# A change to a kernel

A Trainium2 kernel in raw Bass. Each change is traced through the code before it is run; then its result is given, and at the end why.

## The inputs

From the reference program:

~~~python
D_MODEL = 2048
BATCH = 1
SEQ = 256
DEPTH = 2
N_A_LAYERS = DEPTH // 2
N_B_LAYERS = DEPTH - N_A_LAYERS
HEAD_DIM = 128
ROT_DIM = HEAD_DIM // 4
ROPE_THETA = 500000.0
NORM_EPS = 1e-6
NEG_INF = -1e30
A_PATTERNS = ((128, 1), (512, 4), (2048, 16))
N_A_GROUPS = len(A_PATTERNS)
A_HEADS = 8
A_GROUP_WIDTH = A_HEADS * HEAD_DIM
A_QKV_WIDTH = N_A_GROUPS * 3 * A_GROUP_WIDTH
BAND_BLOCK = 128
B_HEADS = 8
B_QK_WIDTH = B_HEADS * 2 * HEAD_DIM
B_V_DIM = 2 * HEAD_DIM
B_V_WIDTH = B_HEADS * B_V_DIM
Q_BLOCK = 128
D_FF = 4 * D_MODEL
N_MOD = 6
kernel_name = "yoco_dilated_diffattn_adaln_trunk"
~~~

The reference program's inputs, by name, type and shape:

~~~text
x: float32 [1, 256, 2048]
c: float32 [1, 2048]
positions: int32 [1, 256]
ada_w: float32 [2, 2048, 12288]
ada_b: float32 [2, 12288]
norm_g: float32 [2, 2, 2048]
a_w_qkv: float32 [1, 2048, 9216]
a_q_gain: float32 [1, 3, 128]
a_k_gain: float32 [1, 3, 128]
a_w_o: float32 [1, 1024, 2048]
kv_ada_w: float32 [2048, 4096]
kv_ada_b: float32 [4096]
kv_norm_g: float32 [2048]
kv_w_k: float32 [2048, 2048]
kv_w_v: float32 [2048, 2048]
kv_k_gain: float32 [2, 128]
b_w_q: float32 [1, 2048, 2048]
b_q_gain: float32 [1, 2, 128]
b_lambda: float32 [1, 4, 128]
b_subln_g: float32 [1, 256]
b_w_o: float32 [1, 2048, 2048]
mlp_w1: float32 [2, 2048, 8192]
mlp_w2: float32 [2, 8192, 2048]
~~~

## The kernel

This version passes the check below. Parts that the changes do not touch are left out, as marked.

~~~python
import math
from contextlib import ExitStack
import numpy as np
import concourse.bass as bass
from concourse import mybir
P = 128
SEQ = 256
T = SEQ // P
D = 2048
KT = D // P
NC = 512
PK = 2
PIECES = KT // PK
SLOTS = 6
# ... lines 15 to 17 left out
GROUPS = 3
# ... lines 19 to 26 left out
MAPS = 4
# ... lines 28 to 46 left out
    def up(self, k=1):
        self.n += k
        return self.n
class Counts(dict):
    def __missing__(self, name):
        self[name] = Count()
        return self[name]
def cols(i, size):
    return slice(i * size, (i + 1) * size)
# ... lines 56 to 65 stand in the diff
ADA_GATE = after((1, 3, 5, 7), (0, 2, 4, 6), (0, 2, 4, 6))
ADA_FIRST = after((3, 5, 7), (0, 2, 5), (0, 2, 5, 7), (0, 2, 5), (0, 2, 4), first=3)
ADA_MLP = after(*[(0, 3, 5)] * 5, (0,), *[(0, 3, 5)] * 5, (0,), *[(0, 3, 5)] * 5, (0,),
                (0, 3, 5), (0, 3, 5), (0, 2, 5, 7), (0, 2, 5), (0, 2, 4))
ADA_Q = after((), (0, 5, 7), (0, 5, 7), (0, 5, 7), (0, 3, 6), (0, 5, 7), (0,))
ADA_V = after((7,), (5, 7), (0, 6), (5, 7), (0, 6), (5, 7), (0, 6), (5, 7), (2, 5, 7), (0, 2), first=2)
ADA_GATE_B = after((1, 3, 5, 7), (0, 2, 4, 6), (0, 2, 4, 6))
def trunk(nc, gate_rows, x_in, vecs_in, pos_in, gain_rot_in, gain_cols_in, subg_in, lamb_in, ada_in, bias_cols_in, w_in, out):
    ctx = ExitStack()
    with ctx:
        def sb(name, shape, dt=F32):
            return ctx.enter_context(nc.sbuf_tensor(name, shape, dt))
        sems = {}
        def sem(name):
            if name not in sems:
                sems[name] = ctx.enter_context(nc.semaphore(name))
            return sems[name]
        sb("pad", [P, 96])
        with nc.sbuf_tensor("w_lo", [P, SLOTS, PK * NC], F32R) as w_lo:
            pass
        w_raw = sb("w_raw", [P, SLOTS, PK * NC])
        w_hi = sb("w_hi", [P, SLOTS, PK * NC], F32R)
# ... lines 88 to 91 left out
        work = sb("work", [P, 2 * D])
        hT_hi = sb("hT_hi", [P, KT, T * P], F32R)
        hT_lo = sb("hT_lo", [P, KT, T * P], F32R)
# ... lines 95 to 146 left out
        sb("skip", [P, 112])
        with nc.sbuf_tensor("mid_hi", [P, KT, T * P], F32R) as mid_hi, \
                nc.sbuf_tensor("mid_lo", [P, KT, T * P], F32R) as mid_lo:
# ... lines 150 to 161 left out
        main = [[ctx.enter_context(nc.psum_tensor(f"main{p}{t}", [P, NC], F32)) for t in range(T)] for p in range(2)]
        tr = [ctx.enter_context(nc.psum_tensor(f"tr{b}", [P, NC], F32)) for b in range(2)]
        sc = ctx.enter_context(nc.psum_tensor("sc", [P, NC], F32))
        ov = ctx.enter_context(nc.psum_tensor("ov", [P, NC], F32))
        sta = st_a[:, :].rearrange("p (t n) -> p t n", t=T)
        stb = st_b[:, :].rearrange("p (t n) -> p t n", t=T)
        stx = st_x[:, :].rearrange("p (t n) -> p t n", t=T)
        gate_flat = gate[:, :, :].rearrange("p n c -> p (n c)")
        gate_parts = gate_rows.rearrange("g (k q r) -> g q k r", q=4, r=32)
        c_banks = [main[0][0], main[0][1], main[1][0], main[1][1]]
# ... lines 172 to 177 stand in the diff
        hi_done = sem("hi_done")
        lo_done = sem("lo_done")
        mm_done = sem("mm_done")
        ada_in = [sem(f"ada_in{s}") for s in range(ADA_SLOTS)]
        ada_start_in = [sem(f"ada_start_in{s}") for s in range(len(ada_start))]
        ada_used = sem("ada_used")
        c_ready, c_wide, c_spread = sem("c_ready"), sem("c_wide"), sem("c_spread")
        gate_col, gate_turn, gate_out, gate_in = sem("gate_col"), sem("gate_turn"), sem("gate_out"), sem("gate_in")
        read_out = [sem(f"read_out{p}") for p in range(2)]
        tr_free = [sem(f"tr_free{b}") for b in range(2)]
# ... lines 188 to 193 stand in the diff
        ov_full, ov_free = sem("ov_full"), sem("ov_free")
        rms_done, rstd_done, scaled, roped = sem("rms_done"), sem("rstd_done"), sem("scaled"), sem("roped")
        staged, staged_v = sem("staged"), sem("staged_v")
        tile_done, x_half, x_sq_last = sem("tile_done"), sem("x_half"), sem("x_sq_last")
        x_rms, x_rstd, x_done = sem("x_rms"), sem("x_rstd"), sem("x_done")
        relu_done = sem("relu_done")
        smx_done, p_done, mix_done = sem("smx_done"), sem("p_done"), sem("mix_done")
        sub_rms, den_inv = sem("sub_rms"), sem("den_inv")
        x_sq, x_sum = sem("x_sq"), sem("x_sum")
        seq_v, seq_a, seq_g = sem("seq_v"), sem("seq_a"), sem("seq_g")
        vec_in, bias_in, small_in, gain_in = sem("vec_in"), sem("bias_in"), sem("small_in"), sem("gain_in")
        x_in_done, stored = sem("x_in_done"), sem("stored")
        consts, trig, c_exp, gates_clear = sem("consts"), sem("trig"), sem("c_exp"), sem("gates_clear")
        eps_set, dist_done, residue_done = sem("eps_set"), sem("dist_done"), sem("residue_done")
        vec_done, lam_dot, lam_exp, trig_done = sem("vec_done"), sem("lam_dot"), sem("lam_exp"), sem("trig_done")
        block = ctx.enter_context(nc.Block())
        @block.sync
        def _(sp):
            n = Counts()
            def weight_piece():
                n["w"].up()
                s = (n["w"].n - 1) % SLOTS
                sp.wait_ge(mm_done, n["w"].n)
                sp.dma_start(w_raw[:, s, :], wv[n["w"].n - 1]).then_inc(raw_in[s], 16)
            def ada_piece():
                n["ada"].up()
                s = (n["ada"].n - 1) % ADA_SLOTS
                sp.wait_ge(ada_used, n["ada"].n)
                sp.dma_start(ada_raw[:, s, :], av[n["ada"].n - 1]).then_inc(ada_in[s], 16)
            def gate_write(g):
                sp.wait_ge(gate_turn, g + 1)
                for q in range(4):
                    sp.dma_start(gate_parts[g, q], gate_turned[32 * q:32 * q + KT, g, :]).then_inc(gate_out, 16)
# ... lines 227 to 231 left out
            def chunk(ch, pieces=PIECES, ada=(), then={}):
                for j in range(pieces):
                    weight_piece()
                    if (ch, j) in ada:
                        ada_piece()
                    if j in then:
                        then[j]()
            sp.dma_start(cols_in[0:96, :], vecs_in).then_inc(vec_in, 16)
            sp.dma_start(biasc[:, :, :], bias_cols_in).then_inc(bias_in, 16)
            sp.dma_start(xs[:, :, :], x_in.rearrange("(t p) d -> p t d", p=P)).then_inc(x_in_done, 16)
            def first_ada(i):
                s = i % len(ada_start)
                if i >= len(ada_start):
# ... lines 245 to 266 stand in the diff
            chunk(0)
            gate_steps = {3: {1: lambda: gate_write(1), 4: lambda: gate_read(1, 4)}}
            for ch in range(8):
                chunk(ch, ada=ADA_GATE + ADA_FIRST, then=gate_steps.get(ch, {}))
            for ch in range(8 + 8 + 7):
                chunk(ch, ada=ADA_MLP)
# ... lines 273 to 287 left out
            for c in range(3):
                sp.wait_ge(x_done, 4 + 16 + 4 + 12 + c + 1)
                sp.dma_start(rows[:, :, cols(c, NC)], xs[:, :, cols(c, NC)]).then_inc(stored, 16)
            for t in range(T):
                sp.wait_ge(*((x_half, 4), (x_done, 4 + 16 + 4 + 16))[t])
                sp.dma_start(rows[:, t, cols(3, NC)], xs[:, t, cols(3, NC)]).then_inc(stored, 16)
            sp.wait_ge(stored, 5 * 16)
        @block.tensor
        def _(pe):
            n = Counts()
            def claim_tr(b):
                n[f"tr{b}"].up()
                pe.wait_ge(tr_free[b], n[f"tr{b}"].n)
# ... lines 301 to 309 stand in the diff
                        ready(j)
                    pe.wait_ge(lo_done, n["w"].n)
                    for k in range(PK):
                        kt = PK * j + k
# ... lines 314 to 320 stand in the diff
                    last.then_inc(mm_done, 1)
                    for step in (side or {}).get(j, ()):
                        step()
            def piece(par, pairs, hi, lo, j, s, tiles):
                for k in range(PK):
                    kt, wc = PK * j + k, cols(k, NC)
                    for t in tiles:
                        acc_ps, tc = main[par][t], cols(t, P)
                        pe.matmul(acc_ps[:, :], hi[:, kt, tc], w_hi[:, s, wc], start=(kt == 0), stop=False)
                        pe.matmul(acc_ps[:, :], hi[:, kt, tc], w_lo[:, s, wc], start=False, stop=False)
                        last = pe.matmul(acc_ps[:, :], lo[:, kt, tc], w_hi[:, s, wc], start=False,
                                         stop=(kt == PK * pairs - 1))
                return last
            def next_piece():
                n["w"].up()
                pe.wait_ge(lo_done, n["w"].n)
                return (n["w"].n - 1) % SLOTS
            def unit(u):
                b = u % 2
                claim_tr(b)
                ready = (staged_v, staged)[b]
                pe.wait_ge(ready, n[("staged_v", "staged")[b]].up())
                for k in range(2 * PK):
                    last = pe.transpose(tr[b][:, cols(k, P)], stx[:, b, cols(k, P)], ident[:, :])
                last.then_inc(hT_full, 1)
            def gemm_leave(par, pairs, hi, lo, side=None, units=True):
                claim_main(par)
                for j in range(pairs - HOLD):
                    piece(par, pairs, hi, lo, j, next_piece(), range(T)).then_inc(mm_done, 1)
# ... lines 350 to 356 left out
                for j, s in held:
                    piece(par, pairs, hi, lo, j, s, (1,)).then_inc(mm_done, 1)
# ... lines 359 to 362 left out
            def gemm_arrive(par):
# ... lines 364 to 367 left out
                for j in range(HOLD):
                    held.append((j, next_piece()))
                    pe.wait_ge(hT_split, made + j + 1)
# ... lines 371 to 374 left out
                for j, s in held:
                    pe.wait_ge(hT_split, made + HOLD + j + 1)
                    piece(par, PIECES, hT_hi, hT_lo, j, s, (1,)).then_inc(mm_done, 1)
# ... lines 378 to 381 left out
                for j in range(HOLD, PIECES):
                    s = next_piece()
                    pe.wait_ge(hT_split, made + HOLD + j + 1)
                    piece(par, PIECES, hT_hi, hT_lo, j, s, range(T)).then_inc(mm_done, 1)
# ... lines 386 to 391 left out
            def build(pairs=PIECES, source=None, modulate=True, ahead=4, between=0):
                first, made, made_split = [n["tr0"].n, n["tr1"].n], [0], n["split"].n
# ... lines 394 to 405 left out
                def ready(j):
                    if modulate:
                        pe.wait_ge(hT_split, made_split + j + 1)
                    else:
                        late = between if j >= pairs - 2 else 0
                        pe.wait_ge(tr_free[j % 2], first[j % 2] + j // 2 + 2 + late)
# ... lines 412 to 421 left out
            def scores(m, q0=0):
                def step():
# ... lines 424 to 426 left out
                    pe.wait_ge(sc_free, n["sc"].up())
                    q, k = qT[:, q0 + m, :], kT[:, m, :]
                    pe.matmul(sc[:, 0:P], q[:, 0:P], k[:, 0:P], start=True, stop=True)
                    pe.matmul(sc[:, P:3 * P], q[:, P:2 * P], k[:, :], start=True, stop=True).then_inc(sc_full, 1)
                return step
            def p_transposes(i, m, ready, name):
                def step():
                    pe.wait_ge(ready, n[name].up())
# ... lines 435 to 446 left out
            def values_ready(par, back):
                pe.wait_ge(read_out[par], n[f"ro{par}"].n + 1 - back)
            def pv_pair(pair, par, back, later=(0, 0)):
                def step():
                    pe.wait_ge(ov_free, n["ov"].up())
# ... lines 452 to 457 left out
            def pv_head(h, back, later=0):
                def step():
                    pe.wait_ge(ov_free, n["ov"].up())
# ... lines 461 to 495 left out
            def first_two(pairs, early, side):
                order = [(c, j) for js in (range(early), range(early, pairs)) for c in range(2) for j in js]
                for i, (c, j) in enumerate(order):
# ... lines 499 to 503 left out
                    piece(c, pairs, hT_hi, hT_lo, j, s, range(T)).then_inc(mm_done, 1)
# ... lines 505 to 507 left out
            pe.sem_inc(mm_done, SLOTS)
# ... lines 509 to 512 left out
            def spread_c():
                for q in range(4):
                    for k in range(4):
                        last = pe.matmul(c_banks[q][:, cols(k, P)], c_act[:, 4 * q + k:4 * q + k + 1].to_broadcast([P, P]),
                                         ident[:, :], start=True, stop=True)
                    last.then_inc(c_wide, 1)
            def first_transposes(j):
                claim_tr(j % 2)
# ... lines 521 to 558 stand in the diff
                gemm(0, *h, side=also(scores_, qk))
                early = {}
                if last:
                    ahead = attn_a(1, 0)[0]
# ... lines 563 to 577 left out
            def mlp(final):
                gemm_arrive(0)
                def block(last=False):
                    first = [n["tr0"].n, n["tr1"].n]
                    def hidden(par):
                        def step():
                            pe.wait_ge(read_out[par], n[f"ro{par}"].n + 1)
# ... lines 585 to 590 left out
                    def mid_ready(j):
                        pe.wait_ge(tr_free[j % 2], first[j % 2] + j // 2 + 2)
# ... lines 593 to 612 left out
            gemm(0, *h, side=qk, ready=lambda j: pe.wait_ge(hT_split, kept_split + j + 1))
# ... lines 614 to 623 left out
            def head_done(j):
                def step():
                    pe.wait_ge(ov_free, n["ov"].n + j - 6)
# ... lines 627 to 630 left out
            pe.wait_ge(ov_free, n["ov"].n + 1)
# ... lines 632 to 634 left out
                                  8: [head_done(6)], 9: [head_done(7)]})
            gemm(0, *h)
            gemm_leave(1, *h)
            mlp(True)
# ... lines 639 to 644 stand in the diff
                act.wait_ge(raw_in[s], 16 * (fills + 1))
                act.activation(w_hi[:, s, :], w_raw[:, s, :], ACT.Copy).then_inc(hi_done, 1)
            def chunk(pieces, side=None):
                for j in range(pieces + 1):
                    for step in (side or {}).get(j, ()):
                        step()
                    if j < pieces:
                        split()
            def ended(back):
                act.wait_ge(mm_done, n["w"].n + SLOTS - back)
# ... lines 655 to 663 stand in the diff
                            square = places[t][:, m * P:(m + 1) * P] if places else st_b[:, i * P:(i + 1) * P]
                            last = act.activation(square, main[par][t][:, m * P:(m + 1) * P],
                                                  ACT.Square, accum_out=ssq[:, i:i + 1])
                    chained(last)
                    act.activation(rms[:, :], ssq[:, :], ACT.Sqrt, bias=eps_t[:, :], scale=1.0 / HD).then_inc(rms_done, 1)
                return step
            def qk_scale(par):
                def step():
                    act.wait_ge(rstd_done, n["rstd"].up())
                    act.wait_ge(qk_full, n["qk"].n)
                    for t in range(T):
                        for m in range(MAPS):
                            i = t * MAPS + m
                            last = act.activation(sta[:, t, m * P:(m + 1) * P], main[par][t][:, m * P:(m + 1) * P],
                                                  ACT.Copy, scale=rstd[:, i:i + 1])
                    last.then_inc(scaled, 1)
                    act.wait_ge(scaled, n["scaled"].up())
                    act.sem_inc(read_out[par], 1)
                return step
            def move_tile0(dst, first, kinds=1):
                def step():
                    n["qk"].up(2)
                    act.wait_ge(qk_full, n["qk"].n - 1)
                    source = tr[0][:, :].rearrange("p (m n) -> p m n", m=MAPS)
                    for c in range(kinds):
                        last = act.activation(dst[:, c::kinds, 0:P], source[:, c::kinds, :], ACT.Copy,
                                              scale=gain_cols[:, first + c:first + c + 1])
                    last.then_inc(tr_free[0], 1)
                return step
            def values(par, back=4):
                def step():
                    ended(back)
                    act.activation(vv[:, 0, :], main[par][0][:, :], ACT.Copy)
                    act.activation(vv[:, 1, :], main[par][1][:, :], ACT.Copy).then_inc(read_out[par], 1)
                return step
            def exps():
                def step():
                    act.wait_ge(smx_done, n["smx"].up())
                    act.activation(corr8[:, :], diff8[:, :], ACT.Exp)
                    for m in range(MAPS):
                        act.activation(sm[:, m, 0:P], sm[:, m, 0:P], ACT.Exp, bias=neg8[:, 2 * m:2 * m + 1],
                                       accum_out=d8[:, 2 * m:2 * m + 1])
                        act.activation(sm[:, m, P:3 * P], sm[:, m, P:3 * P], ACT.Exp, bias=neg8[:, 2 * m + 1:2 * m + 2],
                                       accum_out=d8[:, 2 * m + 1:2 * m + 2]).then_inc(p_done, 1)
                return step
# ... lines 709 to 717 left out
            def move_pt():
                n["pt"].up(2)
                act.wait_ge(pt_full, n["pt"].n - 1)
                act.activation(pT[:, 0, :], tr[0][:, 0:3 * P], ACT.Copy).then_inc(tr_free[0], 1)
            def sub_stats():
                act.wait_ge(ov_full, n["ov"].up())
# ... lines 724 to 739 left out
            def root():
                act.wait_ge(x_sum, n["xs"].up())
                act.activation(rmsx[:, :], sumx[:, :], ACT.Sqrt, bias=eps_t[:, :], scale=1.0 / D).then_inc(x_rms, 1)
            def first_values():
                ended(7)
                act.activation(vv[:, 0, :], sc[:, :], ACT.Copy).then_inc(sc_free, 1)
                act.activation(vv[:, 1, :], ov[:, :], ACT.Copy).then_inc(ov_free, 1)
            def dots(count):
                act.wait_ge(ada_used, ADA_SLOTS + count)
            def high(j, sections, first=False, back=4):
                bank = tr[j % 2]
                def step():
                    if j == 0 and not first:
                        ended(back)
                    n["hT"].up()
                    act.wait_ge(hT_full, n["hT"].n)
                    source = bank[:, :]
                    if sections:
# ... lines 758 to 764 stand in the diff
                            g_col, s_col = (modc[:, x, PK * j + k:PK * j + k + 1] for x in sections)
                            part = slice(k * T * P, (k + 1) * T * P)
                            last = act.activation(stb[:, j % 2, part], bank[:, part], ACT.Identity, bias=s_col,
                                                  scale=g_col)
                        last.then_inc(modulated, 1)
                        act.wait_ge(modulated, n["modulated"].up())
                        source = stb[:, j % 2, :]
                    act.activation(hT_hi[:, PK * j:PK * (j + 1), :].rearrange("p k n -> p (k n)"), source,
                                   ACT.Copy).then_inc(hi_part, 1)
                return step
            def kept_high(j, sections):
                def step():
# ... lines 777 to 779 left out
                    act.wait_ge(hT_split, n["modulated"].n - 1)
                    for k in range(PK):
                        kt = PK * j + k
# ... lines 783 to 785 left out
                    last.then_inc(modulated, 1)
                    act.wait_ge(modulated, n["modulated"].up())
                    act.activation(hT_hi[:, PK * j:PK * (j + 1), :].rearrange("p k n -> p (k n)"), stb[:, j % 2, :],
                                   ACT.Copy).then_inc(hi_part, 1)
# ... lines 790 to 802 left out
            def tile_root(t):
                def step():
                    ready = (x_half, x_done)[t]
                    act.wait_ge(ready, n[("half", "x")[t]].up())
# ... lines 807 to 812 left out
                    act.activation(rmsx[:, t:t + 1], ssx[:, t, 3:4], ACT.Sqrt, bias=partx[:, t:t + 1],
                                   scale=1.0 / D).then_inc(x_rms, 1)
                return step
            def high_unit(u, sections):
                t, quad = divmod(u, 2)
                def step():
# ... lines 819 to 821 left out
                    act.wait_ge(hT_split, n["modulated"].n - 2 * u + 2 * max(u - 1, 0))
                    for j in (2 * quad, 2 * quad + 1):
                        for k in range(PK):
                            part = cols(PK * (j % 2) + k, P)
# ... lines 826 to 828 left out
                        last.then_inc(modulated, 1)
                        act.wait_ge(modulated, n["modulated"].up())
                        act.activation(hT_hi[:, PK * j:PK * (j + 1), cols(t, P)],
                                       stb[:, u % 2, cols(j % 2, PK * P)].rearrange("p (k n) -> p k n", k=PK),
                                       ACT.Copy).then_inc(hi_part, 1)
# ... lines 834 to 857 left out
            for q in range(2):
                act.wait_ge(c_wide, q + 1)
                act.activation(c_row[:, cols(q, NC)], c_banks[q][:, :], ACT.Copy).then_inc(c_spread, 1)
            act.wait_ge(x_in_done, 16)
            for c in range(4):
# ... lines 863 to 874 stand in the diff
            def group(g, last):
# ... lines 876 to 886 stand in the diff
                    chunk(PIECES, {4: [values(1)], 8: [exps()]})
            for g in range(GROUPS):
                group(g, g == GROUPS - 1)
            heads = [high(j, None, back=SLOTS) for j in range(PIECES)]
            chunk(PIECES // 2, {3: heads[0:2], 4: [values(1), exps(), move_pt]})
# ... lines 892 to 894 left out
            def mlp(final, sections):
                chunk(PIECES, arrive([squares_of(2)], sections))
                def block(last=False):
                    def relu(par):
                        def step():
# ... lines 900 to 906 left out
                            last.then_inc(read_out[par], 1)
                        return step
                    def mid(c):
                        def step():
                            for kp in range(2):
                                act.wait_ge(mid_full, n["mid"].up())
                                kt = 4 * c + PK * kp
                                act.activation(mid_hi[:, kt:kt + PK, :],
                                               tr[kp][:, :].rearrange("p (k n) -> p k n", k=PK),
                                               ACT.Copy).then_inc(hi_part, 1)
# ... lines 917 to 951 left out
        def _(dve):
            n = Counts()
            def chained(ins):
                ins.then_inc(seq_v, 1)
                dve.wait_ge(seq_v, n["seq"].up())
            def split():
                n["w"].up()
                s = (n["w"].n - 1) % SLOTS
                dve.wait_ge(hi_done, n["w"].n)
                dve.tensor_tensor(w_lo[:, s, :], w_raw[:, s, :], w_hi[:, s, :].bitcast(F32),
                                  ALU.subtract).then_inc(lo_done, 1)
            def dot(piece, section, kt):
                out = gate_cols[:, section - GATE, kt:kt + 1] if section >= GATE else modc[:, section, kt:kt + 1]
                gain = vec[:, V_G + GAIN_OF[section], kt:kt + 1] if section in GAIN_OF else 1.0
                dve.tensor_tensor_reduce(piece, piece, c_row[:, :], gain, biasc[:, section, kt:kt + 1], ALU.mult, ALU.add,
                                         out).then_inc(ada_used, 1)
            def ada_piece():
                fills, s = divmod(n["landed"].n, ADA_SLOTS)
                i, kt = divmod(n["landed"].n, KT)
# ... lines 971 to 973 left out
                if SECTIONS[i] >= GATE and kt == KT - 1:
                    dve.wait_ge(ada_used, ADA_SLOTS + 2 * KT + n["landed"].n)
# ... lines 976 to 982 left out
            def chunk(ch, pieces, side=None, ada=()):
                for j in range(pieces + 1):
                    for step in (side or {}).get(j, ()):
                        step()
                    if j < pieces:
                        split()
                        if (ch, j) in ada:
                            ada_piece()
            def settled():
                chained(dve.memset(scratch[:, :], 0.0))
            def invert_rms():
                dve.wait_ge(rms_done, n["rms"].up())
                dve.reciprocal(rstd[:, :], rms[:, :]).then_inc(rstd_done, 1)
            def rope(first, kinds=1):
                def step():
                    dve.wait_ge(scaled, n["scaled"].up())
                    rotary = st_a[:, :].rearrange("p (m e) -> p m e", e=HD)[:, :, 0:ROT]
                    swapped = rotary.rearrange("p m (h e) -> p m h e", h=2)[:, :, ::-1, :]
                    by_kind = rotary.rearrange("p (m c) e -> p m c e", c=kinds)
                    gain = gain_rot[:, first:first + kinds, :].unsqueeze(1)
                    chained(dve.tensor_tensor(by_kind, by_kind,
                                              gain.to_broadcast([P, T * MAPS // kinds, kinds, ROT]), ALU.mult))
                    dve.tensor_tensor(rot[:, 0], rotary, cos8[:, :, :], ALU.mult)
                    chained(dve.tensor_tensor(rot[:, 1].rearrange("p m (h e) -> p m h e", h=2), swapped,
                                              sin8[:, :, :, :], ALU.mult))
                    dve.tensor_tensor(rotary, rot[:, 0], rot[:, 1], ALU.add).then_inc(roped, 1)
                return step
# ... lines 1010 to 1018 left out
            def mask_scores(m, mask):
                def step():
                    dve.wait_ge(sc_full, n["sc"].up())
# ... lines 1022 to 1027 left out
            def running_max(quad):
                def step():
                    dve.wait_ge(sc_free, n["sc"].n + 1)
# ... lines 1031 to 1035 left out
            def negate_max(head):
                def step():
                    dve.wait_ge(sc_free, n["sc"].n + 1)
# ... lines 1039 to 1048 left out
            def merged():
                settled()
                dve.sem_inc(den_inv, 1)
            def merge(quad, pair, den_too=True):
                def step():
                    dve.wait_ge(ov_full, n["ov"].up())
# ... lines 1055 to 1097 left out
            def pair(j, keep=False):
                def step():
                    dve.wait_ge(hi_part, n["hi"].up())
# ... lines 1101 to 1118 left out
            def low_of_heads(j):
                def step():
                    dve.wait_ge(hi_part, n["hi"].up())
                    low(j, tr[j % 2][:, :], tr_free[j % 2])
                return step
            def sum_x():
                dve.wait_ge(x_sq, n["sq"].up(4))
                chained(dve.tensor_tensor(pairx[:, :, :], ssx[:, :, 0:2], ssx[:, :, 2:4], ALU.add))
                dve.tensor_tensor(sumx[:, :], pairx[:, :, 0], pairx[:, :, 1], ALU.add).then_inc(x_sum, 1)
            def sum_part():
# ... lines 1129 to 1131 left out
                dve.tensor_scalar(partx[:, :], sumx[:, :], 1.0 / D, EPS, ALU.mult, ALU.add).then_inc(x_sum, 1)
# ... lines 1133 to 1145 left out
            def low_unit(u, keep):
                t, quad = divmod(u, 2)
                def step():
                    for j in (2 * quad, 2 * quad + 1):
                        dve.wait_ge(hi_part, n["hi"].up())
                        if j % 2 and not keep:
                            dve.memset(marks[:, u:u + 1], 0.0).then_inc(tr_free[u % 2], 1)
                        part = hT_hi[:, PK * j:PK * (j + 1), cols(t, P)]
                        dve.tensor_tensor(hT_lo[:, PK * j:PK * (j + 1), cols(t, P)],
                                          stb[:, u % 2, cols(j % 2, PK * P)].rearrange("p (k n) -> p k n", k=PK),
                                          part.bitcast(F32), ALU.subtract).then_inc(hT_split, 1)
                return step
            def leave(t, back=0):
                def step():
# ... lines 1160 to 1166 left out
                    if t == 1:
                        dve.sem_inc(read_out[1], 1)
                    xc = xs[:, t, cols(3, NC)]
                    dve.tensor_tensor(xc, xc, sta[:, t, :], ALU.add).then_inc((x_half, x_done)[t], 1)
# ... lines 1171 to 1189 left out
            def ended(back):
                dve.wait_ge(mm_done, n["w"].n + SLOTS - back)
# ... lines 1192 to 1206 left out
            dve.sem_inc(ada_used, ADA_SLOTS)
            for done in tr_free:
                dve.sem_inc(done, 1)
# ... lines 1210 to 1220 left out
            dve.sem_inc(vec_done, 1)
# ... lines 1222 to 1235 left out
            for q in range(2, 4):
                dve.wait_ge(c_wide, q + 1)
                dve.tensor_copy(c_row[:, cols(q, NC)], c_banks[q][:, :]).then_inc(c_spread, 1)
            dve.wait_ge(c_spread, 4)
            for free in read_out:
                dve.sem_inc(free, 1)
            def angles():
# ... lines 1243 to 1254 left out
                chained(dve.tensor_scalar(turns[:, :], turns[:, :], -magic, None, ALU.add))
                c1 = 6.28125
                c2 = round((2 * math.pi - c1) * 2 ** 20) / 2 ** 20
                for part in (c1, c2, 2 * math.pi - c1 - c2):
                    chained(dve.scalar_tensor_tensor(out=ang, in0=turns[:, :], scalar=-part, in1=ang, op0=ALU.mult,
                                                     op1=ALU.add))
# ... lines 1261 to 1277 stand in the diff
                    dve.wait_ge(lam_exp, 1)
# ... lines 1279 to 1286 stand in the diff
                def step():
                    settled()
                    dve.reciprocal(rden[:, quad * 8:(quad + 1) * 8], den[:, quad, :]).then_inc(den_inv, 1)
                return step
# ... lines 1291 to 1297 stand in the diff
                    qkv_chunk(1, {4: [invert_rms], 5: [rope(GROUPS + g)], 8: [move_tile1(k4, GROUPS + g)]})
                    qkv_chunk(2, {})
# ... lines 1300 to 1306 stand in the diff
                if not last:
                    qkv_chunk(5, {4: [sc4[0]], 5: [sc4[1]], 6: [sc4[2]], 7: [sc4[3]], 8: [running_max(1)]})
            dve.wait_ge(consts, 3)
# ... lines 1310 to 1313 left out
            sc4 = [mask_scores(m, masks[:, GROUPS - 1, :]) for m in range(MAPS)]
# ... lines 1315 to 1323 left out
            def mlp(ada, first_ada):
                chunk(0, PIECES, arrive(soon=bool(ada)))
                def mid(c):
                    def step():
                        for kp in range(2):
                            dve.wait_ge(mid_full, n["mid"].up())
                            dve.wait_ge(hi_part, n["hi"].up())
                            kt = 4 * c + PK * kp
# ... lines 1332 to 1336 left out
                def block(i, last=False):
                    sides = [{7: [mid(c - 1)]} for c in range(1, 5)]
                    first = i == 0
# ... lines 1340 to 1379 left out
        def _(pool):
# ... lines 1381 to 1384 left out
            def stage(pairs, source):
# ... lines 1386 to 1437 left out
def kernel(**inputs):
# ... lines 1439 to 1446 left out
    ada = [w for w, _ in order]
    ada[10:12] = [ada[11], ada[10]]
    by_column = [w.T.reshape(KT, P, D) for w in ada]
    first = np.stack([w.reshape(PIECES, PK, P, D) for w in by_column[0:2]], axis=1)
# ... lines 1451 to 1456 left out
    def first_two(rows, early):
        w = rows.reshape(4, -1, P, PK * NC)
        two = [w[c, js] for js in (slice(0, early), slice(early, None)) for c in range(2)]
        return np.concatenate([*two, *w[2:4]]).reshape(-1, PK * NC)
    qkv = f["a_w_qkv"][0].reshape(D, GROUPS, 3, 2, NC)
    stream = []
    for g in range(GROUPS):
# ... lines 1464 to 1470 stand in the diff
            stream.append(pieces(f["b_w_q"][0]))
            for u in range(4):
                stream += [pieces(f["kv_w_k"][:, cols(u, NC)]), pieces(f["kv_w_v"][:, cols(u, NC)])]
            stream.append(first_two(pieces(f["b_w_o"][0]), 6))
        for b in range(4):
            stream += [pieces(f["mlp_w1"][layer][:, cols(b, D)]), pieces(f["mlp_w2"][layer][cols(b, D)])]
# ... lines 1477 to 1500 left out
~~~

## The check

Each version is built for the chip and then run in the instruction-level simulator with its race detector on. The run must end, and the outputs must be finite and agree with the reference within bounds. A version can fail by a data race, a semaphore race, a deadlock, NaN or inf, wrong values, a read of memory that it has not written, or a refusal by the build. The simulator fills memory that was never written with NaN and refuses most reads of bytes that still belong to an earlier tile.

## Change 1, to the kernel above

~~~diff
--- before.py
+++ after.py
@@ -56,10 +56,24 @@
 def after(*lists, first=0):
     return [(c, j) for c, js in enumerate(lists, first) for j in js]
 FIRST_PIECES = 4
+A_, B_, Q_, K_, V_ = range(5)
+EARLY = 4
+def first_stage(j):
+    if j < EARLY:
+        return [(A_, j), (B_, j), (Q_, j)]
+    if j == EARLY:
+        return [(K_, 0), (V_, 0), (Q_, j)]
+    if j < PIECES:
+        return [(K_, j - EARLY), (V_, j - EARLY), (K_, j - 1), (V_, j - 1), (Q_, j)]
+    return [(K_, PIECES - 1), (V_, PIECES - 1)]
+FIRST_STAGES = [first_stage(j) for j in range(PIECES + 1)]
+FIRST_ENDS = [sum(len(st) for st in FIRST_STAGES[:j + 1]) for j in range(PIECES + 1)]
 ADA_QKV = [((g, c), j) for g, c, js in (
-    (0, 2, (4, 7)), (0, 3, (0, 5, 7)), (0, 4, (0, 2, 5, 7)), (0, 5, (0, 1, 2, 7)), (1, 0, (0, 5, 7)),
-    (1, 1, (0, 5, 7)), (1, 2, (0, 2, 4, 6)), (1, 3, (0, 5, 7)), (1, 4, (0, 5, 7)), (1, 5, (0, 2, 7)),
-    (2, 0, (0, 5, 7)), (2, 1, (0, 5, 7)), (2, 2, (0, 2, 4, 6)), (2, 3, (0, 5, 7)), (2, 4, (0, 5, 7))) for j in js]
+    (0, 2, (4, 7)), (0, 3, (0, 2, 5, 7)), (0, 4, (0, 2, 5, 7)), (0, 5, (0, 1, 2, 7)), (1, 0, (0, 5, 7)),
+    (1, 1, (0, 3, 5, 7)), (1, 2, (0, 2)), (1, 3, (0, 2, 5, 7)), (1, 4, (0, 5, 7)), (1, 5, (0, 2, 7)),
+    (2, 0, (0, 5, 7)), (2, 1, (0, 3, 5, 7)), (2, 2, (0, 2)), (2, 3, (0, 5, 7)), (2, 4, (0, 5, 7))) for j in js]
+def qkv_pieces(g, c):
+    return PIECES - EARLY if g and c == 2 else PIECES
 DRAIN = 2
 HOLD = 4
 ADA_WO = after((0, 2), first=3)
@@ -172,6 +186,7 @@
         xnT = work[:, :].rearrange("p (k n) -> p k n", n=T * P)
         group_out = work[:, 0:D].rearrange("p (h t e) -> p h t e", t=T, e=HD)
         head_out = work[:, :].rearrange("p (h t e) -> p h t e", t=T, e=2 * HD)
+        partial = work[:, D:2 * D].rearrange("p (a t n) -> p a t n", a=2, t=T)
         wv = w_in.rearrange("(n p) c -> n p c", p=P)
         av = ada_in.rearrange("(n p) c -> n p c", p=P)
         raw_in = [sem(f"raw_in{s}") for s in range(SLOTS)]
@@ -188,6 +203,7 @@
         vec_full = sem("vec_full")
         hT_full, mid_full, qk_full, pt_full = sem("hT_full"), sem("mid_full"), sem("qk_full"), sem("pt_full")
         modulated = sem("modulated")
+        partial_out, partial_in = sem("partial_out"), sem("partial_in")
         hT_split = sem("hT_split")
         hi_part = sem("hi_part")
         sc_full, sc_free = sem("sc_full"), sem("sc_free")
@@ -245,22 +261,25 @@
                     sp.wait_ge(ada_used, ADA_SLOTS + i + 1 - len(ada_start))
                 sp.dma_start(ada_start[s], av[i]).then_inc(ada_start_in[s], 16)
             for j in range(PIECES):
+                count = len(FIRST_STAGES[j])
                 for a in range(FIRST_PIECES):
                     first_ada(FIRST_PIECES * j + a)
-                    if a >= 2:
+                    if a >= FIRST_PIECES + 1 - count:
                         weight_piece()
                 weight_piece()
                 if j == 0:
                     sp.dma_start(pos_i[:, :], pos_in).then_inc(small_in, 16)
                     sp.dma_start(st_a[:, 0:NC], lamb_in.partition_broadcast(P)).then_inc(small_in, 16)
             n["ada"].up(2 * KT)
+            for _ in FIRST_STAGES[PIECES]:
+                weight_piece()
             sp.dma_start(gain_rot[:, :, :].rearrange("p g e -> p (g e)"),
                          gain_rot_in.partition_broadcast(P)).then_inc(gain_in, 16)
             sp.dma_start(gain_cols[ROT:P, :], gain_cols_in).then_inc(gain_in, 16)
             sp.dma_start(subg[:, :], subg_in.partition_broadcast(P)).then_inc(gain_in, 16)
             for g in range(GROUPS):
                 for c in range(0 if g else 2, 6 if g < GROUPS - 1 else 5):
-                    chunk((g, c), ada=ADA_QKV)
+                    chunk((g, c), qkv_pieces(g, c), ADA_QKV)
             gate_steps = {0: {3: lambda: gate_write(0)}, 1: {2: lambda: gate_read(0, 0)}}
             for ch in range(4):
                 chunk(ch, PIECES // 2, after((2, 3)) + ADA_WO, gate_steps.get(ch, {}))
@@ -301,9 +320,9 @@
             def claim_main(par):
                 n[f"ro{par}"].up()
                 pe.wait_ge(read_out[par], n[f"ro{par}"].n)
-            def gemm(par, pairs, hi, lo, side=None, ready=None):
+            def gemm(par, pairs, hi, lo, side=None, ready=None, first=0):
                 claim_main(par)
-                for j in range(pairs):
+                for j in range(first, pairs):
                     n["w"].up()
                     s = (n["w"].n - 1) % SLOTS
                     if ready:
@@ -314,7 +333,7 @@
                         wc = slice(k * NC, (k + 1) * NC)
                         for t in range(T):
                             acc_ps, tc = main[par][t], slice(t * P, (t + 1) * P)
-                            pe.matmul(acc_ps[:, :], hi[:, kt, tc], w_hi[:, s, wc], start=(kt == 0), stop=False)
+                            pe.matmul(acc_ps[:, :], hi[:, kt, tc], w_hi[:, s, wc], start=(kt == PK * first), stop=False)
                             pe.matmul(acc_ps[:, :], hi[:, kt, tc], w_lo[:, s, wc], start=False, stop=False)
                             last = pe.matmul(acc_ps[:, :], lo[:, kt, tc], w_hi[:, s, wc], start=False,
                                              stop=(kt == PK * pairs - 1))
@@ -521,38 +540,66 @@
                 pe.wait_ge(staged, n["staged"].up())
                 pair_transposes(j % 2, lambda k, t: stx[:, j % 2, (t * PK + k) * P:(t * PK + k + 1) * P]
                                 ).then_inc(hT_full, 1)
-            def first_piece(j, part):
-                if j == 0 and part < 2:
-                    claim_main(1 - part)
-                if j == 0 and part == 2:
+            first_banks = {A_: main[0], B_: (sc, ov), Q_: main[1], K_: main[0], V_: (sc, ov)}
+            first_end = {A_: EARLY - 1, B_: EARLY - 1, Q_: PIECES - 1, K_: PIECES - 1, V_: PIECES - 1}
+            def first_claim(what):
+                if what == A_:
+                    claim_main(0)
+                if what == B_:
                     pe.wait_ge(x_sq, 4)
-                if part == 0:
-                    pe.wait_ge(modulated, j + 1)
+                if what == Q_:
+                    claim_main(1)
+                if what == K_:
+                    pe.wait_ge(partial_out, 1)
+                if what == V_:
+                    pe.wait_ge(partial_out, 2)
+            def first_whole(what, j):
+                pe.wait_ge(modulated, j + 1)
                 fills, s = divmod(n["w"].n, SLOTS)
                 n["w"].up()
                 pe.wait_ge(raw_in[s], 16 * (fills + 1))
-                banks = (main[1], main[0], (sc, ov))[part]
                 for k in range(PK):
                     for t in range(T):
-                        last = pe.matmul(banks[t][:, :], stb[:, j % 2, cols(k * T + t, P)], w_raw[:, s, cols(k, NC)],
-                                         start=(j == 0 and k == 0), stop=(j == PIECES - 1 and k == PK - 1))
+                        last = pe.matmul(first_banks[what][t][:, :], stb[:, j % 2, cols(k * T + t, P)],
+                                         w_raw[:, s, cols(k, NC)], start=(j == 0 and k == 0),
+                                         stop=(j == first_end[what] and k == PK - 1))
                 last.then_inc(mm_done, 1)
+            def first_split(what, j):
+                s = next_piece()
+                pe.wait_ge(hT_split, j + 1)
+                for k in range(PK):
+                    kt, wc = PK * j + k, cols(k, NC)
+                    for t in range(T):
+                        bank, tc = first_banks[what][t], cols(t, P)
+                        pe.matmul(bank[:, :], hT_hi[:, kt, tc], w_hi[:, s, wc], start=(kt == 0), stop=False)
+                        pe.matmul(bank[:, :], hT_hi[:, kt, tc], w_lo[:, s, wc], start=False, stop=False)
+                        last = pe.matmul(bank[:, :], hT_lo[:, kt, tc], w_hi[:, s, wc], start=False, stop=(kt == KT - 1))
+                last.then_inc(mm_done, 1)
+            def first_piece(what, j):
+                if j == 0:
+                    first_claim(what)
+                if what in (K_, V_):
+                    first_split(what, j)
+                else:
+                    first_whole(what, j)
             pe.wait_ge(c_ready, 1)
             spread_c()
             for j in range(2):
                 first_transposes(j)
             for j in range(PIECES):
-                for part in range(3):
-                    first_piece(j, part)
+                for what, of in FIRST_STAGES[j]:
+                    first_piece(what, of)
                 if j + 2 < PIECES:
                     first_transposes(j + 2)
+            for what, of in FIRST_STAGES[PIECES]:
+                first_piece(what, of)
             n["split"].up(PIECES)
             h = (PIECES, hT_hi, hT_lo)
             def group(g, last):
                 if g:
                     gemm(1, *h, side=also(attn_a(1, 1)[1], qk))
                     gemm(0, *h, side=qk)
-                    gemm(1, *h)
+                    gemm(1, *h, first=EARLY)
                 else:
                     gemm(1, *h, side={1: [qk_transposes], 5: [qk_transposes]})
                 scores_, values_ = attn_a(0, 1)
@@ -639,6 +686,9 @@
         @block.scalar
         def _(act):
             n = Counts()
+            def skip(count):
+                act.sem_inc(hi_done, count)
+                n["w"].up(count)
             def split():
                 n["w"].up()
                 fills, s = divmod(n["w"].n - 1, SLOTS)
@@ -655,9 +705,11 @@
             def chained(ins):
                 ins.then_inc(seq_a, 1)
                 act.wait_ge(seq_a, n["seq"].up())
-            def qk_stats(par, back=4, places=None):
+            def qk_stats(par, back=4, places=None, parts=0):
                 def step():
                     ended(back)
+                    if parts:
+                        act.wait_ge(partial_in, parts)
                     for t in range(T):
                         for m in range(MAPS):
                             i = t * MAPS + m
@@ -758,7 +810,7 @@
                         if first:
                             dots(FIRST_PIECES * (j + 1))
                             if j >= 2:
-                                act.wait_ge(mm_done, SLOTS + 3 * (j - 1))
+                                act.wait_ge(mm_done, SLOTS + FIRST_ENDS[j - 2])
                         if n["modulated"].n >= 2:
                             act.wait_ge(hT_split, n["modulated"].n - 1)
                         for k in range(PK):
@@ -863,12 +915,30 @@
                 squares(c)
             root()
             q4, k4 = qT[:, 0:MAPS, :], kT[:, :, :]
-            act.sem_inc(hi_done, 3 * PIECES)
-            n["w"].up(3 * PIECES)
+            def move_partials():
+                for a, banks in enumerate((main[0], (sc, ov))):
+                    act.wait_ge(mm_done, SLOTS + FIRST_ENDS[EARLY - 1] - 2 + a)
+                    for t in range(T):
+                        last = act.activation(partial[:, a, t, :], banks[t][:, :], ACT.Copy)
+                    last.then_inc(partial_out, 1)
             for j in range(PIECES):
+                if j == EARLY:
+                    move_partials()
+                    skip(FIRST_ENDS[EARLY - 1])
+                    split()
+                    split()
+                if j > EARLY:
+                    skip(1)
+                    for _ in range(3):
+                        split()
                 high(j, (S_SCALE_T0, S_SHIFT_T0), True)()
+                if j > EARLY:
+                    split()
                 if j == 1:
                     tables()
+            skip(1)
+            split()
+            split()
             act.wait_ge(gain_in, 16 * 3)
             act.activation(scratch_a[:, :], eps_t[:, :], ACT.Sqrt)
             unread = (gate[:, 0, :], gate[:, 1, :])
@@ -876,11 +946,11 @@
                 if g:
                     chunk(PIECES, {4: [qk_stats(0), move_pt], 5: [qk_scale(0)], 6: [move_pt], 8: [move_tile0(q4, g)]})
                     chunk(PIECES, {4: [qk_stats(1)], 5: [qk_scale(1)], 8: [move_tile0(k4, GROUPS + g)]})
-                    chunk(PIECES, {4: [values(0)]})
+                    chunk(PIECES - EARLY, {4: [values(0)]})
                 else:
                     chunk(PIECES, {3: [qk_stats(1, 5, unread), qk_scale(1)], 5: [move_tile0(q4, g), qk_stats(0, 6, unread)],
                                    6: [qk_scale(0)], 7: [first_values], 8: [move_tile0(k4, GROUPS + g)]})
-                chunk(PIECES, {4: [qk_stats(1)], 5: [qk_scale(1)], 8: [move_tile0(q4, g), exps()]})
+                chunk(PIECES, {4: [qk_stats(1, parts=g)], 5: [qk_scale(1)], 8: [move_tile0(q4, g), exps()]})
                 chunk(PIECES, {4: [qk_stats(0), move_pt], 5: [qk_scale(0)], 6: [move_pt],
                                8: [move_tile0(k4, GROUPS + g)]})
                 if not last:
@@ -1261,17 +1331,31 @@
                 chained(dve.tensor_scalar(ang, ang, 3.1415925, -3.1415925, ALU.min, ALU.max))
                 chained(dve.tensor_scalar(mag, ang, -1.0, None, ALU.mult))
                 dve.tensor_tensor(mag, mag, ang, ALU.max).then_inc(trig, 1)
+            def skip(count):
+                dve.sem_inc(lo_done, count)
+                n["w"].up(count)
             for j in range(PIECES):
                 first_ada(j, 0)
                 if j == 0:
                     sum_x()
                 else:
                     pair(j - 1)()
+                if j == EARLY:
+                    skip(FIRST_ENDS[EARLY - 1])
+                if j > EARLY:
+                    skip(1)
+                    split()
                 first_ada(j, 1)
                 if j == 0:
                     x_recip()
+                if j >= EARLY:
+                    split()
                 first_ada(j, 2)
+                if j >= EARLY:
+                    split()
                 first_ada(j, 3)
+                if j > EARLY:
+                    split()
                 if j == 0:
                     angles()
                 if j == 2:
@@ -1279,8 +1363,9 @@
                     chained(dve.tensor_tensor(lam[:, 4:5], lam[:, 3:4], lam[:, 2:3], ALU.subtract))
                     chained(dve.tensor_scalar(lam[:, 5:6], lam[:, 4:5], -LAM_INIT, None, ALU.add))
             pair(PIECES - 1)()
-            dve.sem_inc(lo_done, 3 * PIECES)
-            n["w"].up(3 * PIECES)
+            skip(1)
+            split()
+            split()
             n["hT"].up(PIECES + PIECES // 2)
             q4, k4 = qT[:, 0:MAPS, :], kT[:, :, :]
             def invert_den(quad):
@@ -1291,7 +1376,12 @@
             def group(g, last):
                 sc4 = [mask_scores(m, masks[:, g, :]) for m in range(MAPS)]
                 def qkv_chunk(c, side):
-                    chunk((g, c), PIECES, side, ADA_QKV)
+                    chunk((g, c), qkv_pieces(g, c), side, ADA_QKV)
+                def add_partial():
+                    ended(4)
+                    for t in range(T):
+                        last = dve.tensor_tensor(main[1][t][:, :], main[1][t][:, :], partial[:, g - 1, t, :], ALU.add)
+                    last.then_inc(partial_in, 1)
                 if g:
                     qkv_chunk(0, {4: [move_pt, invert_rms], 5: [rope(g), merge(1, 0)], 6: [move_pt],
                                   7: [merge(1, 1)], 8: [move_tile1(q4, g)]})
@@ -1300,7 +1390,7 @@
                 else:
                     qkv_chunk(2, {3: [invert_rms], 4: [rope(g)], 5: [move_tile1(q4, g), invert_rms],
                                   6: [rope(GROUPS + g)], 8: [move_tile1(k4, GROUPS + g)]})
-                qkv_chunk(3, {4: [invert_rms, sc4[0]], 5: [rope(g), sc4[1]], 6: [sc4[2]], 7: [sc4[3]],
+                qkv_chunk(3, {4: [*([add_partial] if g else []), invert_rms, sc4[0]], 5: [rope(g), sc4[1]], 6: [sc4[2]], 7: [sc4[3]],
                               8: [move_tile1(q4, g), running_max(0)]})
                 qkv_chunk(4, {4: [move_pt, invert_rms], 5: [rope(GROUPS + g), merge(0, 0)], 6: [move_pt],
                               7: [merge(0, 1)], 8: [move_tile1(k4, GROUPS + g), *([invert_den(0)] if last else [])]})
@@ -1464,7 +1554,10 @@
         for quad in range(2):
             for part in range(3):
                 stream.append(pieces(qkv[:, g, part, quad]))
-    stream[0:3] = [np.stack([w.reshape(PIECES, P, PK * NC) for w in stream[0:3]], axis=1).reshape(-1, PK * NC)]
+    by_piece = {what: stream[i].reshape(PIECES, P, PK * NC) for what, i in ((A_, 9), (B_, 15), (Q_, 0), (K_, 1), (V_, 2))}
+    for what, i in ((A_, 9), (B_, 15)):
+        stream[i] = by_piece[what][EARLY:].reshape(-1, PK * NC)
+    stream[0:3] = [by_piece[what][j] for stage in FIRST_STAGES for what, j in stage]
     stream.append(first_two(pieces(f["a_w_o"][0]), 2))
     for layer in range(LAYERS):
         if layer:
~~~

### Trace

1. The hunks in order.
- Constants: `FIRST_STAGES`, `FIRST_ENDS`, `EARLY = 4`, a new `ADA_QKV`, and `qkv_pieces`.
- `partial`, a view of `work[:, D:2*D]`.
- Semaphores `partial_out` and `partial_in`.
- SP: a variable number of weight pieces per stage, two pieces after the loop, shorter `(g, 2)` chunks.
- PE `gemm(first=)`, which moves the start flag.
- PE first stage: A and Q whole, B whole in `sc`/`ov`, K and V split in `main[0]` and `sc`/`ov`.
- ACT: `skip` on `hi_done`, `parts` in `qk_stats`, the `FIRST_ENDS` wait, `move_partials`, and interleaved splits.
- DVE: `skip` on `lo_done`, interleaved splits, `add_partial`.
- Host: the reordered weight stream.

2. Stage numbering. Stages 0 to 3 have 3 pieces each, giving ends 3, 6, 9, 12. Stage 4 has 3 (K0 = 13, V0 = 14, Q4 = 15). Stage 5 has 5 (K1 = 16, V1 = 17, K4 = 18, V4 = 19, Q5 = 20). Stage 6 ends at 25, stage 7 at 30, stage 8 at 32. The kinds give 4+4+8+8+8 = 32, which agrees. SP issues a weight for `a >= 5 - count`: with count 3 that is a = 2, 3 plus one, so 3; with count 5 it is a = 1, 2, 3 (and 0) plus one, so 5. The counts agree.

3. Do the ada pieces still total the same? Old lists: 2+3+4+4+3+3+4+3+3+3+3+3+4+3+3 = 48. New: 2+4+4+4+3+4+2+4+3+3+3+4+2+3+3 = 48. Chunks `(1,2)` and `(2,2)` use j = 0 and 2, both below 4. Closed.

4. Is the right weight block shortened? The stream is q0, k0, v0, q1, k1, v1 per group. ACT handles chunk c's result during chunk c+1. In `(g,0)` it moves `q4`, in `(g,1)` `k4`, in `(g,2)` it runs `values(0)`, and in `(g,3)` it moves `q4` again. So `(g,2)` is q1 of group g, index 6g+3, which is 9 and 15. These are exactly the host's A and B, cut by `[EARLY:]`. Closed.

5. Banks of the partials. A3 is piece 10 and B3 is piece 11. `SLOTS + FIRST_ENDS[EARLY - 1] - 2 + a` gives 6+10 and 6+11. PE completes matmuls in order, so A and B are complete when copied. K0 in `main[0]` waits `partial_out` 1, V0 in `sc`/`ov` waits 2; each increment sits on the second copy. The copies are ScalarE reads of PSUM, which is legal. `partial` has 2*2*512 = 2048 columns, as `D` gives. `xnT` and `head_out` cover the same bytes; `group_out` stops at D. The uses of `xnT` are left out, so nothing is concluded there.

6. `gemm(1, *h, first=EARLY)`: the first matmul has kt = 8 and `start=(kt == PK * first)`, also 8. The bank starts cleanly. `add_partial` runs in chunk `(g,3)` at step 4 with `ended(4)`, after all of `(g,2)`. It reads one PSUM and one SBUF input and writes fp32, which is legal. ACT waits `partial_in` g before squaring, and a later claim of `main[1]` waits `read_out`, raised after `qk_scale`. Closed.

7. Can the first stage deadlock? ACT in trip 7 splits up to piece 28 before `high(7)`. SP needs `mm_done` 28 for it, that is 22 pieces complete. Pieces 21 and 22 are K2 and V2, which need `hT_split` 3 and `lo_done` 22, both available from earlier trips. Q5 (piece 20) needs `modulated` 6, from `high(5)`. On `mm_done`, `high(5)` waits for `FIRST_ENDS[3]` only. No cycle appears.

8. ACT counts on `hi_done`. Trip 4: `skip(12)`, then splits 13 and 14, then `high(4)`. Trip 5: `skip(1)` for 15, splits 16, 17, 18, `high(5)`, split 19. Trip 6: `skip(1)` for 20, splits 21 to 23, `high(6)`, split 24. Trip 7: `skip(1)` for 25, splits 26 to 28, `high(7)`, split 29; then `skip(1)` for 30 and splits 31, 32. The sums are right; the order of the increments remains to be checked.

9. Can a skip's increment arrive before the preceding split is complete? `split` attaches its increment to the ACTIVATE: `act.activation(w_hi[:, s, :], w_raw[:, s, :], ACT.Copy).then_inc(hi_done, 1)`. `skip` runs `act.sem_inc(hi_done, count)`. The Trainium skill (PSUM page, engine versus sequencer instructions) says semaphore operations run on the sequencer, which only waits for earlier instructions to be dispatched, so such an increment is no completion signal. The kernel's own `qk_scale` waits `scaled` before `act.sem_inc(read_out[par], 1)`.
   Trip 4 to 5: between split 14 and the skip stands `high(4)`, with `act.wait_ge(modulated, n["modulated"].up())` on a later ACTIVATE of the same FIFO queue. Splits 13 and 14 are complete. This one closes.

10. Trip 5 to 6: the code after `high(5)` is `if j > EARLY: split()`, and the next ACT statement is trip 6's `skip(1)`. No wait stands between them. Completed increments before split 19 total 18 (12 + 2 + 1 + 3). Split 19's ACTIVATE copies 1024 columns, about 1 µs on ScalarE. The skip's increment raises `hi_done` to 19 while it is in flight.

11. Is a waiter there? DVE's split 19 does `dve.wait_ge(hi_done, n["w"].n)` with n = 19. In DVE trip 5 it follows `first_ada(5, 3)`, while ACT's split 19 comes after `high(5)`, whose `dots(24)` needs that same dot. So DVE has only that wait in front of it and can already stand at `hi_done >= 19`. Two different increments can meet it: the split's and the skip's. If the skip's wins, DVE reads `w_hi[:, 0, :]` (slot 18 % 6 = 0) while ACT writes it. Nothing else orders ACT 19 before DVE 19. The same occurs with split 24 and trip 7's skip, and with split 29 and the final `skip(1)`.

12. DVE's `lo_done`: at trip 5, `pair(4)` waits `hi_part`, which needs `dots(20)`, a dot issued after split 14, so split 14 is complete. At trip 6, split 19 follows `first_ada(5, 3)`, and `pair(5)`'s `hi_part` needs only `dots(24)`; the printed lines therefore give no completion of split 19 before `skip(1)`. Part of `pair` is left out, so this second instance is only likely. PE waits `lo_done` 19 for V4 and could be met early.

13. Weighing. Counts, slots, banks and host order close. The fault met first is in ACT: the unordered `sem_inc(hi_done, 1)` directly behind split 19, able to satisfy DVE's wait for 19. It stands on every schedule as an ambiguous semaphore count; the read of `w_hi` slot 0 under ACT's write is its consequence, and would be reported as a data race only if the semaphore check did not speak at the wait. The forecast is a semaphore race, with a data race as the second guess.

Verdict before the run: it fails with a semaphore race (chance of passing: 8 in 100).

### Result

The version read memory that it had not written, or went out of bounds.

~~~text
RuntimeError: Attempt to read data for sbuf tensor w_raw (id: 8) accessed memory that's potentially conflicting with
  - w_lo (line 98, 
~~~

## Trying a fix

Steps 10 to 12 found it. `w_lo` occupies the bytes of `w_raw`: released early at `hi_done` 19, DVE can write `w_lo` slot 0 before ACT's split 19 reads `w_raw`. Each skip must first wait for all counted completions, on `lo_done` too.

~~~diff
--- before.py
+++ after.py
@@ -688,4 +688,5 @@
             n = Counts()
             def skip(count):
+                act.wait_ge(hi_done, n["w"].n)
                 act.sem_inc(hi_done, count)
                 n["w"].up(count)
@@ -1333,4 +1334,5 @@
                 dve.tensor_tensor(mag, mag, ang, ALU.max).then_inc(trig, 1)
             def skip(count):
+                dve.wait_ge(lo_done, n["w"].n)
                 dve.sem_inc(lo_done, count)
                 n["w"].up(count)
~~~

Before each skip, the totals of `hi_done` and `lo_done` equal that engine's `n["w"].n`, so the wait covers the preceding splits and the skip can no longer stand in for one. The first call waits for 0. Each added wait depends only on work already issued by its own engine, so no cycle is added. The main risk is a second fault hidden so far, chiefly in the bytes `partial` shares with `work`, whose other uses are partly left out. Chance of passing: 80 in 100.

The patched version passed the check.

The run passed, so the added waits remove the reported fault; the patched version was not run on a chip. It does not show which split or slot the message meant. The patch cures the fault and keeps the whole change. At each skip, the engine's sequencer now stands until the splits before it have completed; between skips the splits are issued as before. The try's "Each skip must first wait" is stricter than needed: no split precedes the first skip, and step 9 shows that ScalarE's skip in trip 5 was already ordered. The two waits were run only together, so the run does not show that the one on `lo_done` is needed. Steps 10 to 12 had not found the shared bytes.

## Why change 1 failed

The deciding rule is the Trainium skill's, on the PSUM page: a sequencer increment waits only for earlier instructions to be dispatched. Before the change, `act.sem_inc(hi_done, 3 * PIECES)` came ahead of every split, so none was in flight that it could stand in for. A chip would be harmed too: the high part could be taken from overwritten bytes.

The trace in hindsight. Steps 9 to 11 reached the right increment. Step 11's sentence "DVE reads `w_hi[:, 0, :]` (slot 18 % 6 = 0) while ACT writes it" is a real hazard, but it is not the one that the message reports. The step never asked whether `w_lo` and `w_raw` share memory. The printed `with nc.sbuf_tensor("w_lo", ...) as w_lo:` with `pass`, followed by `w_raw = sb("w_raw", ...)`, shows the overlay.

Step 13 then assumed that the semaphore check would speak first and made a data race the second guess. It never weighed the check on bytes belonging to an earlier tile, although the check's description states it.

The recounts hold: 32 first-stage pieces, 48 ada pieces, 18 increments before split 19. Step 12's second instance, `skip(1)` on `lo_done` behind VectorE's split 19, is not shown by the message. The patched version closes it as well, by the wait on `lo_done` inside `skip`.

To carry over. When a change inserts a bare `sem_inc` to keep a count level between engine instructions that also raise it, find the waits that the bare increment could help to pass. For each that is not meant to count it, the bare increment must be ordered after the wait, or after the increments that the wait counted. Waiting for the preceding engine instruction's completion, as the patch does, is one way to get the second. Check also which tensors share the guarded bytes, since that decides how the early pass shows up.
